# A change to a kernel

A Trainium2 kernel in raw Bass. Each change is traced through the code before it is run; then its result is given, and at the end why.

## The inputs

From the reference program:

~~~python
D_MODEL = 1024
BATCH = 1
SEQ = 512
DEPTH = 1
DEC_BATCH = 1
DEC_SEQ = 512
PAST_LEN = 128
MIX_WIDTH = D_MODEL
MLA_WIDTH = MIX_WIDTH // 2
POOL_WIDTH = MIX_WIDTH - MLA_WIDTH
N_HEADS = 8
QK_NOPE_DIM = 64
QK_ROPE_DIM = 32
QK_HEAD_DIM = QK_NOPE_DIM + QK_ROPE_DIM
V_HEAD_DIM = MLA_WIDTH // N_HEADS
Q_LORA_RANK = D_MODEL // 4
KV_LORA_RANK = D_MODEL // 8
ROPE_THETA = 10000.0
Q_BLOCK = 128
POOL_WINDOWS = (2, 4, 8, 16)
N_POOL_GROUPS = len(POOL_WINDOWS)
POOL_GROUP_DIM = POOL_WIDTH // N_POOL_GROUPS
IN_WIDTH = Q_LORA_RANK + KV_LORA_RANK + QK_ROPE_DIM + POOL_WIDTH
D_FF = 2816
CONV_WIDTH = 3
PLE_DIM = 256
EPS = 1e-6
kernel_name = 'hybrid_mla_pool_encoder'
_drawn_inputs = setup_inputs
def setup_inputs(seed: int = 0) -> dict:
    key = jax.random.key(seed)
    ks = jax.random.split(key, 24)
    f32 = jnp.float32
    def nrm(k, shape, fan_in):
        return jax.random.normal(k, shape, f32) * (fan_in ** -0.5)
    def gain(k, shape):
        return 1.0 + 0.05 * jax.random.normal(k, shape, f32)
    L = DEPTH
    return {
        'x_prompt': jax.random.normal(ks[0], (BATCH, SEQ, D_MODEL), f32),
        'x_sample': jax.random.normal(ks[1], (DEC_BATCH, DEC_SEQ, D_MODEL), f32),
        'p_prompt': jax.random.normal(ks[2], (DEPTH, BATCH, SEQ, PLE_DIM), f32),
        'p_sample': jax.random.normal(ks[3], (DEPTH, DEC_BATCH, DEC_SEQ, PLE_DIM), f32),
        'norm1': gain(ks[4], (L, D_MODEL)),
        'w_in': nrm(ks[5], (L, D_MODEL, IN_WIDTH), D_MODEL),
        'q_a_norm': gain(ks[6], (L, Q_LORA_RANK)),
        'w_q_b': nrm(ks[7], (L, Q_LORA_RANK, N_HEADS, QK_HEAD_DIM), Q_LORA_RANK),
        'kv_a_norm': gain(ks[8], (L, KV_LORA_RANK)),
        'w_kv_b': nrm(ks[9], (L, KV_LORA_RANK, N_HEADS, QK_NOPE_DIM + V_HEAD_DIM), KV_LORA_RANK),
        'pool_w': nrm(ks[10], (L, N_POOL_GROUPS, POOL_GROUP_DIM, POOL_GROUP_DIM), POOL_GROUP_DIM),
        'pool_scale': gain(ks[11], (L, POOL_WIDTH)),
        'w_out': nrm(ks[12], (L, MIX_WIDTH, D_MODEL), MIX_WIDTH),
        'norm2': gain(ks[13], (L, D_MODEL)),
        'w_up': nrm(ks[14], (L, D_MODEL, 2 * D_FF), D_MODEL),
        'conv_w': nrm(ks[15], (L, CONV_WIDTH, 2 * D_FF), CONV_WIDTH),
        'conv_b': 0.02 * jax.random.normal(ks[16], (L, 2 * D_FF), f32),
        'w_down': nrm(ks[17], (L, D_FF, D_MODEL), D_FF),
        'norm3': gain(ks[18], (L, D_MODEL)),
        'w_ple_gate': nrm(ks[19], (L, D_MODEL, D_MODEL), D_MODEL),
        'b_ple_gate': 0.02 * jax.random.normal(ks[20], (L, D_MODEL), f32),
        'w_ple_proj': nrm(ks[21], (L, PLE_DIM, D_MODEL), PLE_DIM),
        'final_norm': gain(ks[22], (D_MODEL,)),
    }
def setup_inputs(seed=0):
    import zlib
    import numpy as np
    out = dict(_drawn_inputs(seed))
    spreads = {}
    factors = {'q_a_norm': 8.0,
     'kv_a_norm': 8.0,
     'conv_b': 18.047,
     'norm3': 200.0,
     'b_ple_gate': 200.0,
     'pool_scale': 8.0,
     'norm2': 6.879,
     'p_prompt': 2.794,
     'p_sample': 2.796,
     'w_ple_gate': 3.976,
     'w_ple_proj': 2.785}
    for name, (base, spread) in spreads.items():
        noise = np.random.default_rng([zlib.crc32(name.encode()), seed]).standard_normal(out[name].shape)
        drawn = base * np.exp(spread * noise) if base else spread * noise
        out[name] = __import__('jax').numpy.asarray(drawn.astype(out[name].dtype))
    for name, factor in factors.items():
        out[name] = (out[name] * factor).astype(out[name].dtype)
    return out
~~~

## The kernel

This version passes the check below. Parts that the changes do not touch are left out, as marked.

~~~python
from contextlib import ExitStack
import numpy as np
import concourse.bass as bass
from concourse import mybir
F32 = mybir.dt.float32
F32R = mybir.dt.float32r
ACT = mybir.ActivationFunctionType
ALU = mybir.AluOpType
AX_X = mybir.AxisListType.X
P = 128
D = 1024
S = 512
NSEQ = 2
KT = D // P
TT = S // P
Q_RANK, KV_RANK, ROPE, NOPE, V_DIM, HEADS = 256, 128, 32, 64, 64, 8
HEAD = NOPE + ROPE
# ... lines 18 to 21 left out
FT = FF // P
NPAIR = FT // 2
EPS = 1e-6
LINE = 16
N1 = 4 * 2 * FT
N2, N3, GQ = N1 + KT, N1 + 2 * KT, N1 + 3 * KT
GKV, PSC, BG = GQ + 2, GQ + 3, GQ + 7
NPAR = BG + KT
T_IN, T_POOL, T_ATT, T_OUT = 0, 6, 9, 17
POOL_TILE = {3: 2, 2: 3, 1: 4, 0: 7}
MIX_BANK = (6, 7, 4, 5, 6, 7, 6, 7)
T_UP = T_OUT + NSEQ * KT
T_DN = T_UP
NU = 7 * NPAIR
T_GATE = T_DN + NU
DN_G = (0, None, 2, None, None, 1, None)
DN_S = (None, 1, None, 2, 0, None, 3)
DN_W = ((0, 0), None, (1, 0), None, None, None, (1, 1))
DN_T = (None, 3, None, 1, 0, 2, None)
DN_FRESH = (0, 1, 4)
DN_ADD = ((1, 4), (1, 0), (0, 4), (0, 4), (0, 0), (1, 4))
X3 = tuple((s, b + m) for s, b in ((1, 0), (0, 4), (0, 0), (1, 4)) for m in range(4))
# ... lines 44 to 49 stand in the diff
UP_SLOT = {"1": 0, "6": 1, "5": 2, "2": 3, "7": 0, "3": 1, "4": 2}
UP_COUNT = {"2": 1, "1": 2, "6": 3, "5": 4, "7": 5, "3": 6, "4": 7}
ENTRY = ("1", "5", "6", "2", "7", "3", "4")
PIECE = {"1": 0, "2": 4, "b": 8, "3": 12, "5": 16, "6": 20, "7": 24, "4": 28}
WHOLE_DONE = (1, 2, 4, 8)
def encoder(nc, x, p_in, w, y, consts):
    with ExitStack() as ctx:
        def sb(name, shape, dt=F32):
            return ctx.enter_context(nc.sbuf_tensor(name, shape, dt))
        def sem(name):
            return ctx.enter_context(nc.semaphore(name))
        par = sb("par", [P, LINE * -(-NPAR // LINE)])
        XT = sb("XT", [P, NSEQ * KT * S])
        XH = sb("XH", [P, NSEQ, KT, S], F32R)
        XL = sb("XL", [P, NSEQ, KT, S], F32R)
        XS = (1, 0)
        xt = XT[:, :].rearrange("p (s k t) -> p s k t", s=NSEQ, k=KT)
        R = sb("R", [P, NSEQ, S])
        ident = sb("ident", [P, P])
        ones = sb("ones", [P, P])
# ... lines 70 to 77 left out
        SF = sb("SF", [P, LINE * -(-5124 // LINE)])
# ... lines 79 to 84 left out
        xtok = [v.rearrange("p (a d) -> p a d", a=TT) for v in (SF[:, 0:TT * D], TL[:, 0:TT * D])]
        prow = XT[:, 4096 - 512:4096].rearrange("p (a d) -> p a d", a=4)
        SQ = SF[:, 0:1024].rearrange("p (s t) -> p s t", s=NSEQ)
        SQT = SF[:, 1024:1536]
        ub = SF[:, 1540:1540 + 2 * UB].rearrange("p (s t) -> p s t", s=NSEQ)
        w1, w2 = SF[:, 2596:2596 + UB], SF[:, 3124:3124 + UB]
        win = [(w1, w2), (TL[:, 4 * D - 2 * UB:4 * D - UB], TL[:, 4 * D - UB:4 * D])]
        tab_q, tab_k = SF[:, 4096:4608], SF[:, 4608:5120]
# ... lines 93 to 95 left out
        PB = [SF[:, 0:512], SF[:, 512:1024], SF[:, 4608:5120]]
        VB = [v.rearrange("p (k d) -> p k d", d=P) for v in (SF[:, 3072:4096], SF[:, 1536:2560])]
        QF = R
        QTMP = SQT
        DR = [SF[:, 2560:3072], diag[:, :, :].rearrange("p t q -> p (t q)")]
# ... lines 101 to 107 left out
        SG = SF[:, 0:2048].rearrange("p (f s t) -> p f s t", f=2, s=NSEQ)
        CV = SF[:, 2048:3072].rearrange("p (s t) -> p s t", s=NSEQ)
        M5C = SF[:, 3072:4096].rearrange("p (f t) -> p f t", f=2)
        E1 = SF[:, 4096:5120].rearrange("p (f t) -> p f t", f=2)
# ... lines 112 to 132 left out
        MOVE = {"1": (XH[:, 0, 0:4], XL[:, 0, 0:4]), "2": (XH[:, 0, 4:8], XL[:, 0, 4:8]),
                "5": (XH[:, 1, 0:4], XL[:, 1, 0:4]), "3": (XH[:, 1, 4:8], XL[:, 1, 4:8]),
# ... lines 135 to 139 left out
        PTR = SF[:, 2048:4096].rearrange("p (a t) -> p a t", a=4)
        GH, GL = flat_g[:, 0], flat_g[:, 1]
        sq3 = [SF[:, 2052:2564], SF[:, 2564:3076]]
        ptok = TL[:, 8 * D:10 * D].rearrange("p (s t d) -> p s t d", s=NSEQ, t=TT)
        PLR = SF[:, 3076:3588].rearrange("p (a k m) -> p a k m", a=2, k=2)
        GZ = SF[:, 3588:4612].rearrange("p (a t) -> p a t", a=2)
        GS = [SF[:, 4612:5124], SF[:, 1540:2052]]
# ... lines 147 to 152 left out
        ps = [ctx.enter_context(nc.psum_tensor(f"ps{b}", [P, 512], F32)) for b in range(8)]
# ... lines 154 to 173 left out
        consts_set, par_tr, par_copied = sem("consts_set"), sem("par_tr"), sem("par_copied")
        x_tr, x_hi, x_split, x_sq = sem("x_tr"), sem("x_hi"), sem("x_split"), sem("x_sq")
# ... lines 176 to 198 left out
        m_done, m_copied, m_summed = sem("m_done"), sem("m_copied"), sem("m_summed")
        tap1, tap0, conv_done, silu_done, g_ready = (sem(n) for n in (
            "tap1", "tap0", "conv_done", "silu_done", "g_ready"))
        cp_ready = sem("cp_ready")
        g_hi, g_lo, dn_tile, dn_ready, dn_free = (sem(n) for n in ("g_hi", "g_lo", "dn_tile", "dn_ready", "dn_free"))
        x3_sq, p_tr_ready, p_hi, p_lo = (sem(n) for n in ("x3_sq", "p_tr_ready", "p_hi", "p_lo"))
        pl_hi, pl_lo = sem("pl_hi"), sem("pl_lo")
        gate_ready, ple_ready, gz_ready, sig_ready, gp_ready, x4_ready = (sem(n) for n in (
            "gate_ready", "ple_ready", "gz_ready", "sig_ready", "gp_ready", "x4_ready"))
        f_tr, f_sq, f_sum, f_v, f_r, f_out = (sem(n) for n in ("f_tr", "f_sq", "f_sum", "f_v", "f_r", "f_out"))
        block = ctx.enter_context(nc.Block())
        def slot(n):
            return (n if n < T_GATE else n + 1) % 2
        def d_slot(n):
            return (n + 3) % 4
# ... lines 214 to 219 stand in the diff
            pe.matmul(out, wh, xh, start=first, stop=False, skip_group_check=skip)
            pe.matmul(out, wh, xl, start=False, stop=False, skip_group_check=skip)
            return pe.matmul(out, wl, xh, start=False, stop=last, skip_group_check=skip)
        def p_buf(v):
            return PB[v % 3]
        def s_bank(v):
            return ps[(2, 3, 1)[v % 3]]
        def kv_place(i):
            return (slot(T_ATT), 5) if i == 0 else (slot(T_ATT + 1), 0)
        def split_kv_hi(act, i, free, count):
            a, b = kv_place(i)
            act.wait_ge(free, count)
            act.activation(WH[:, a, b:b + 2, :].rearrange("p c (h d) -> p h c d", h=2),
                           WR[:, a, b:b + 2, :].rearrange("p h (c d) -> p h c d", c=2), ACT.Copy).then_inc(w_hi, 1)
        def split_kv_lo(dve, i, count):
# ... lines 235 to 240 left out
        def split_w_hi(act, n, free, count, cols=KT, base=0):
            if free is not None:
                act.wait_ge(free, count)
            act.activation(WH[:, slot(n), base:cols, :], WR[:, slot(n), base:cols, :], ACT.Copy).then_inc(w_hi, 1)
        def split_w_lo(dve, n, count, cols=KT, base=0):
            dve.wait_ge(w_hi, count + 1)
            dve.tensor_tensor(WL[:, slot(n), base:cols, :], WR[:, slot(n), base:cols, :],
                              WH[:, slot(n), base:cols, :].bitcast(F32), ALU.subtract).then_inc(w_lo, 1)
        def diff_pair(q):
# ... lines 250 to 254 left out
            return XH[:, s, 4, :], XL[:, s, 4, :]
# ... lines 256 to 282 left out
            else:
                done(eng.tensor_scalar(mean_u, mid, 1.0 / POOL_WINDOWS[g], 1.0, ALU.mult, ALU.mult))
                eng.wait_ge(chain[s], steps)
                done(eng.tensor_tensor(mean_u, mean_u, u[:, PAD:PAD + S], ALU.subtract))
            eng.wait_ge(chain[s], steps)
            eng.tensor_tensor(PD[:, s, g, 0:PAD], e0, u[:, PAD:2 * PAD], ALU.subtract)
            eng.tensor_tensor(PD[:, s, g, S - PAD:S], e1, u[:, S:S + PAD], ALU.subtract).then_inc(diff_ready[s], 1)
            eng.wait_ge(diff_ready[s], 4 - g)
            return steps
        def wtile(v):
            return v.rearrange("(k p) m -> p k m", p=P)
        @block.sync
        def _(sp):
            sp.dma_start(ident[:, :], consts["ident"]).then_inc(ident_in, 16)
            cols_in = [320, 256, 416 + 3 * P, 416 + 2 * P, 416 + P, 0, None, 128, 416]
# ... lines 298 to 309 stand in the diff
            load_in(2)
            sp.wait_ge(x_sq, 2 * TT)
            sp.dma_start(tab_q, consts["rope_q"]).then_inc(tabs_in, 16)
            sp.dma_start(tab_k, consts["rope_k"]).then_inc(tabs_in, 16)
            sp.dma_start(edge[:, :, :], consts["pool_edge"].partition_broadcast(P)).then_inc(edge_in, 16)
            sp.wait_ge(x_split, 2 * KT)
            load_in(3)
            for h in (1, 0):
                sp.dma_start(xt_dram[:, h * 4096:(h + 1) * 4096], XT[:, h * 4096:(h + 1) * 4096]).then_inc(xt_spilled[h], 16)
            for n in range(4, T_POOL):
                load_in(n)
            sp.wait_ge(w_lo, T_POOL - 1)
            sp.dma_start(WR[:, slot(T_POOL), 5:8, :], w["pool_w"][1:4].rearrange("g c d -> c g d")).then_inc(poolw_in, 16)
            for n in range(T_POOL + 1, T_ATT):
                load_in(n)
# ... lines 325 to 346 left out
            def store_x2(piece, s, a, b):
                cols = slice((XS[s] * KT + a) * S, (XS[s] * KT + b) * S)
# ... lines 349 to 437 left out
            def load_down(n):
                p, k = divmod(n, NPAIR)
# ... lines 440 to 447 left out
            def load_g(n):
                p, k = divmod(n, NPAIR)
# ... lines 450 to 466 left out
            for n in range(4, NU):
# ... lines 468 to 480 left out
                if n == 8:
                    sp.wait_ge(conv_done, 4 * FT)
                    sp.wait_ge(pt_out, 16)
                    sp.dma_start(SF[:, 2048:4096], pt_dram).then_inc(p_in_sem, 16)
# ... lines 485 to 500 left out
                    sp.wait_ge(p_lo, 4)
                sp.dma_start(PLR[:, k % 2], wtile(w["w_ple_proj"][:, m * P:(m + 1) * P])).then_inc(ple_in[k % 2], 16)
            for k in range(NSEQ * KT):
                gate_load(k)
                ple_load(k)
                if k == KT:
                    sp.wait_ge(dn_ready, 28)
                    sp.dma_start(gain_row, w["final_norm"].partition_broadcast(P)).then_inc(row_in, 16)
                if k == NSEQ * KT - 3:
                    store(0)
            store(1)
            for a in range(3):
                sp.wait_ge(out_done[a], 16 * ((NSEQ * TT + 2 - a) // 3))
        @block.tensor
        def _(pe):
# ... lines 516 to 524 stand in the diff
            def in_tile(a, s, kts=range(KT), fresh=False):
                n = a + (a >= T_POOL)
                for k in kts:
                    if fresh:
                        pe.wait_ge(x_split, s * KT + k + 1)
                    ins = mm3(pe, ps[2 * (a % 2) + s][:, :], WH[:, slot(n), k, :], WL[:, slot(n), k, :],
                              XH[:, s, k, :], XL[:, s, k, :], k == 0, k == KT - 1)
                    if k == KT - 1:
                        ins.then_inc(acc_ready, 1)
            def mix(q):
                g, s = 3 - q // 2, q % 2
                n = T_POOL if g else T_ATT
                pe.wait_ge(w_lo, n + 1)
                pe.wait_ge(d_lo, q + 1)
                if q >= 4:
                    pe.wait_ge(mix_hi, q - 3 if q < 6 else q - 1)
                elif q >= 2:
                    pe.wait_ge(c_applied, 2)
                else:
                    pe.wait_ge(v_ready, 2)
                hi, lo = diff_pair(q)
                ins = mm3(pe, ps[MIX_BANK[q]][:, :], WH[:, slot(n), 4 + g, :], WL[:, slot(n), 4 + g, :], hi, lo, True, True)
                ins.then_inc(mix_ready, 1)
            def sums(bank, s):
                for t in range(TT):
                    ins = pe.matmul(ps[bank][:, s * TT + t:s * TT + t + 1], SQ[:, s, t * P:(t + 1) * P], ones[:, 0:1],
                                    start=True, stop=True)
                return ins
            def spread(q, bank):
                pe.wait_ge(diag_ready, q + 1)
                pe.matmul(ps[bank][:, :], ones[:, :], diag[:, :, :], start=True, stop=True).then_inc(rb_ready, 1)
# ... lines 556 to 562 stand in the diff
            pe.transpose(ps[7][:, 0:88], prow[0:88, 0, :], ident[0:88, 0:88])
            pe.transpose(ps[7][:, 88:176], prow[0:88, 1, :], ident[0:88, 0:88])
            pe.wait_ge(gains_in, 16 * 6)
            rest = NPAR - N2
            pe.transpose(ps[7][:, 256:256 + rest], prow[0:rest, 2, :], ident[0:rest, 0:rest]).then_inc(par_tr, 1)
# ... lines 568 to 575 stand in the diff
                        mix(q)
                pe.wait_ge(w_lo, a + (a >= T_POOL) + 1)
                for s in range(NSEQ):
                    if a >= 2:
                        pe.wait_ge(acc_free, 2 * (a - 2) + s + 1)
                    if a == 7:
                        if s == 0:
                            in_tile(a, s, range(4))
                            pe.wait_ge(sq_ready, 4)
                            pe.wait_ge(v_ready, 3)
                            sums(6, 1).then_inc(ss_ready, 1)
                            in_tile(a, s, range(4, KT))
                            pe.wait_ge(mix_hi, 3)
                            spread(B_Q, 4)
                        else:
                            in_tile(a, s, range(6))
# ... lines 592 to 601 stand in the diff
                        mix(4)
                        mix(5)
                if a == 2:
                    pe.wait_ge(sq_ready, 2)
                    for s in range(NSEQ):
                        ins = sums(6, s)
                    ins.then_inc(ss_ready, 1)
                if a == 3:
                    pe.wait_ge(r_copied, 2)
                    spread(B_KV, 4)
                if a == 6:
                    pe.wait_ge(mix_hi, 5)
                    pe.wait_ge(sq_ready, 3)
                    sums(6, 0).then_inc(ss_ready, 1)
            def project_q(i, j, free, count):
                s, h = divmod(j, 2)
# ... lines 618 to 633 left out
            def values(i, s):
# ... lines 635 to 638 left out
                elif i >= 2:
# ... lines 640 to 649 left out
            def scores(i, u):
                j, t = divmod(u, TT)
                s, h = divmod(j, 2)
# ... lines 653 to 670 left out
            def weigh(i, s, ks):
                if ks[0] == 0:
# ... lines 673 to 676 left out
                    for h in range(2):
                        ins = pe.matmul(ps[7][h * V_DIM:(h + 1) * V_DIM, :], ones[:, 0:V_DIM], DR[h], start=True, stop=True)
# ... lines 679 to 689 left out
            def pair(i, last):
                for u in range(4 * TT):
# ... lines 692 to 694 left out
                    elif not last:
# ... lines 696 to 757 left out
            def out_tile(s, i, c, fresh=False, first=False):
                n = T_OUT + s * KT + c
                pe.wait_ge(w_lo, i * 4 + (n + 1))
                if not fresh:
                    pe.wait_ge(x2_ready, i * 4 + (s * KT + c - 3))
                for e, k in enumerate([4, 5, 6, 7, 0, 1, 2, 3]):
# ... lines 764 to 767 left out
                    ins = mm3(pe, ps[c][:, :], WH[:, slot(n), k, :], WL[:, slot(n), k, :],
                              XH[:, s, k, :], XL[:, s, k, :], e == 0, e == KT - 1)
# ... lines 770 to 778 left out
            for m in range(KT):
                out_tile(0, m // 4, m % 4, fresh=m < 4, first=m == 0)
# ... lines 781 to 788 left out
            for m in range(KT):
# ... lines 790 to 794 left out
                if m == 1:
                    spread(B_X2, 4)
            def product(kind, f, k_slot, ks=range(4), fresh=False):
                hi, lo = MOVE[kind]
                wh, wl = up_w(WH, k_slot), up_w(WL, k_slot)
                for k in ks:
                    if fresh:
# ... lines 802 to 806 left out
            def whole(c, ks=range(KT)):
                s, val = divmod(c, 2)
                pe.wait_ge(uw_lo, 7 if val else 3)
                pe.wait_ge(x2_ready, KT + c + 5)
                for k in ks:
                    pe.wait_ge(b_lo, KT * s + k + 1)
                    hi, lo = (XH[:, s, k, :], XL[:, s, k, :]) if s == 0 or k >= 4 else (v[:, k, :] for v in MOVE["b"])
# ... lines 814 to 816 left out
            def entry(kind):
# ... lines 818 to 825 left out
                product(kind, 1, idx % 4, fresh=True)
# ... lines 827 to 843 left out
            def down(n):
                p, k = divmod(n, NPAIR)
# ... lines 846 to 848 left out
                for m in range(4):
                    if k == 0:
                        if p < 2:
                            pe.wait_ge(conv_done, 4 * FT - 4 * (1 - p))
                        elif p == 2:
# ... lines 854 to 865 left out
            for t in range(TT):
                pe.matmul(ps[6][:, TT + t:TT + t + 1], SQ[:, 1, t * P:(t + 1) * P], ones[:, 0:1], start=True, stop=False)
                ins = pe.matmul(ps[6][:, TT + t:TT + t + 1], SQT[:, t * P:(t + 1) * P], ones[:, 0:1], start=False, stop=True)
            ins.then_inc(ss_ready, 1)
            whole(0, range(2, KT))
            spread(B_X2 + 1, 5)
# ... lines 872 to 886 left out
            spread(B_X3, 7)
            def gate(k):
                s, m = divmod(k, KT)
# ... lines 890 to 895 left out
                for a in range(KT):
                    if m == 0:
                        pe.wait_ge(b_lo, 32 + X3_AT[s, a] + 1)
                    ins = mm3(pe, ps[4 + c][:, :], WH[:, slot(n), a, :], WL[:, slot(n), a, :],
                              XH[:, s, a, :], XL[:, s, a, :], a == 0, a == KT - 1)
# ... lines 901 to 910 left out
            def turn_x4(s, tiles=range(TT)):
                for t in tiles:
                    for h in range(2):
# ... lines 914 to 916 left out
                        for f in range(4):
                            ins = pe.transpose(f_bank(g)[:, f * P:(f + 1) * P],
                                               xt[:, XS[s], 4 * h + f, t * P:(t + 1) * P], ident[:, :])
# ... lines 920 to 929 left out
            spread(B_X3 + 1, 3)
# ... lines 931 to 939 left out
            pe.wait_ge(x4_ready, 2 * KT)
            turn_x4(1)
        @block.scalar
        def _(act):
            act.dma_start(prow[0:KT, 3, :], w["norm1"].rearrange("(k p) -> k p", p=P)).then_inc(norm1_in, 16)
            small = [("norm2", 8), ("norm3", 8), ("q_a_norm", 2), ("kv_a_norm", 1), ("pool_scale", 4),
                     ("b_ple_gate", 8)]
            r = 0
            for name, k in small:
                act.dma_start(prow[r:r + k, 2, :], w[name].rearrange("(k p) -> k p", p=P)).then_inc(gains_in, 16)
                r += k
            taps = [w["conv_w"][k] for k in range(3)] + [w["conv_b"]]
            for k in range(4):
                h = (k % 2) * 44
                act.dma_start(prow[h:h + 44, k // 2, :], taps[k].rearrange("(k p) -> k p", p=P)).then_inc(taps_in, 16)
# ... lines 955 to 961 stand in the diff
                    if s + t:
# ... lines 963 to 979 stand in the diff
                act.activation(R[:, q % 2, :], ps[bank][:, :], ACT.Copy).then_inc(r_copied, 1)
            def c_split(c, s):
                act.activation(CHL[:, 0, c, s, :], cs[:, c, s, :], ACT.Copy).then_inc(c_hi, 1)
            def diff_hi(q):
                g, s = 3 - q // 2, q % 2
                act.wait_ge(diff_ready[s], 4 - g)
                if q == 6:
                    act.wait_ge(acc_ready, 16)
                act.activation(diff_pair(q)[0], PD[:, s, g, :], ACT.Copy).then_inc(d_hi, 1)
            def mix_out(q):
                g, s = 3 - q // 2, q % 2
                act.wait_ge(mix_ready, q + 1)
                act.activation(PD[:, s, g, :] if g else XH[:, s, 4, :], ps[MIX_BANK[q]][:, :], ACT.Copy,
                               scale=par[:, PSC + g:PSC + g + 1]).then_inc(mix_hi, 1)
            def keep(q):
                g, s = 3 - q // 2, q % 2
                act.wait_ge(mix_hi, q + 1)
                act.activation(XH[:, s, 4 + g, :], PD[:, s, g, :], ACT.Copy).then_inc(keep_hi, 1)
# ... lines 998 to 1001 left out
            copy_r(B_X, 4)
            copy_r(B_X + 1, 5)
            for s in range(NSEQ):
                act.wait_ge(kr_ready, s + 1)
                for h in range(2):
                    act.activation(KH[NOPE:HEAD, s, h, :], SQ[NOPE:HEAD, s, :], ACT.Copy).then_inc(kr_hi, 1)
# ... lines 1008 to 1037 left out
            def k_split(i, s):
# ... lines 1039 to 1042 left out
                for h in range(2):
                    act.activation(KH[0:NOPE, s, h, :], ps[bank][h * NOPE:(h + 1) * NOPE, :], ACT.Copy).then_inc(k_hi, 1)
            def q_split(i, j):
                s, h = divmod(j, 2)
# ... lines 1047 to 1049 left out
                act.activation(QH[0:HEAD, s, h, :], QF[0:HEAD, j % 2, :], ACT.Copy).then_inc(q_hi, 1)
            def values(i, s):
# ... lines 1052 to 1054 left out
                act.activation(VB[i % 2][:, s * TT:(s + 1) * TT, :],
                               ps[7 if i else 4 + s][:, :].rearrange("p (k d) -> p k d", k=TT), ACT.Copy).then_inc(v_copied, 1)
# ... lines 1057 to 1063 left out
            def turned(i, u):
                j, t = divmod(u, TT)
# ... lines 1066 to 1071 left out
                act.activation(PT[:, (j + 2) % 4, :, t * P:(t + 1) * P],
                               ps[4 + u % 2][:, :].rearrange("p (k q) -> p k q", k=TT), ACT.Copy).then_inc(pt_ready, 1)
            def row_scale(i, s):
# ... lines 1075 to 1077 left out
                act.activation(RB[:, :], ps[7][:, :], ACT.Copy).then_inc(rr_copied, 1)
            def output(i, s):
                act.wait_ge(o_norm, i * 2 + s + 1)
                act.activation(XH[:, s, i, :], RB[:, :], ACT.Copy).then_inc(o_hi, 1)
            def pair(i, last):
                for u in range(4 * TT):
# ... lines 1084 to 1086 left out
                    elif not last:
# ... lines 1088 to 1176 left out
            def piece_hi(out, raw, free, count):
                act.wait_ge(free, count)
                act.activation(out, raw, ACT.Copy).then_inc(b_hi, 1)
            def up_hi(raw, free, count, slot_free, slot_count, k_slot):
                act.wait_ge(free, count)
                act.wait_ge(slot_free, slot_count)
                act.activation(up_w(WH, k_slot), raw, ACT.Copy).then_inc(uw_hi, 1)
            for m in range(KT):
                ring_hi(T_OUT + m + 2, 0, wo_ready, m + 1)
                if m == 3:
                    for a in range(4):
                        act.wait_ge(p_tr_ready, a + 1)
                        act.activation(PTS[:, a, :], ps[4 + a][:, :], ACT.Copy).then_inc(p_hi, 1)
            for m in range(KT - 2):
                ring_hi(T_OUT + KT + m + 2, 0, wo_ready, KT + m + 1)
                if m < 2:
                    for r in range(2):
                        act.wait_ge(raw_in[0][r], 32)
                    act.activation(EWH[:, m], RAWE[:, m], ACT.Copy).then_inc(uw_hi, 3 + m)
                if m >= 2:
                    for k in range(2 * m - 4, 2 * m - 2):
                        piece_hi(XH[:, 0, k, :], xt[:, XS[0], k, :], t_ready, k + 1)
# ... lines 1199 to 1203 left out
            act.activation(SQT, xt[:, XS[1], KT - 1, :], ACT.Square).then_inc(x_sq, 1)
            up_hi(quarter(1, 1), raw_in[1][1], 32, wo_ready, 2 * KT, 3)
            def copy_m1(i, f, steady=True):
# ... lines 1207 to 1209 left out
                act.activation(E1[:, f, :], ps[4 * f][:, :], ACT.Copy).then_inc(m_copied, 1 if steady else 2)
            def copy_m5(i, f, steady=True):
# ... lines 1212 to 1214 left out
                act.activation(M5C[:, f, :], ps[4 * f + 2][:, :], ACT.Copy).then_inc(m_copied, 1 if steady else 2)
            def taps_of(q, val, f):
                return col[:, CP + 2 * (2 * q + val) + f:CP + 2 * (2 * q + val) + f + 1]
            def centre(out, bank, val, f):
                act.activation(out, ps[4 * f + bank][:, :], ACT.Identity, scale=taps_of(1, val, f), bias=taps_of(3, val, f)).then_inc(tap1, 1)
# ... lines 1220 to 1245 left out
            for k in range(KT):
                piece_hi((MOVE["b"][0][:, k, :] if k < 4 else XH[:, 1, k, :]), xt[:, XS[1], k, :], t_ready, KT + k + 1)
            for k in range(4):
                piece_hi(XH[:, 1, k, :], xt[:, XS[0], k, :], t_ready, 2 * KT + k + 1)
            copy_m1(0, 1, False)
            up_hi(quarter(1, 2), ws_ready, 4, m_done, entry_at("1"), 0)
            for k in range(4):
                piece_hi(MOVE["6"][0][:, k, :], xt[:, XS[0], k, :], t_ready, 2 * KT + 4 + k + 1)
# ... lines 1254 to 1257 left out
            for k in range(4):
                piece_hi(MOVE["7"][0][:, k, :], xt[:, XS[1], k, :], tp_ready, k + 1)
            up_hi(quarter(1, 3), raw_in[1][1], 32, m_done, entry_at("6"), 2)
            whole_centre(1)
            for k in range(4):
                piece_hi(MOVE["4"][0][:, k, :], xt[:, XS[0], 4 + k, :], t4_ready, k + 1)
# ... lines 1264 to 1306 left out
            def down_w(n):
# ... lines 1308 to 1312 left out
                act.activation(up_w(WH, d_slot(n)), up_w(WR, d_slot(n)), ACT.Copy).then_inc(w_hi, 1)
            def down_g(n):
# ... lines 1315 to 1319 left out
                act.activation(GH[:, n % 4, :], AR[:, n % 4, :], ACT.Copy).then_inc(g_hi, 1)
# ... lines 1321 to 1339 left out
            def m1_copy(m):
                act.wait_ge(dn_ready, m + 1)
                act.activation(M1C[:, m, :], ps[m][:, :], ACT.Copy).then_inc(m_copied, 1)
            def x3_hi_of(j):
                s, m = X3[j]
                act.wait_ge(dn_free, X3_ADDED[j])
                act.activation(XH[:, s, m, :], xt[:, XS[s], m, :], ACT.Copy,
                               scale=par[:, N3 + m:N3 + m + 1]).then_inc(b_hi, 1)
# ... lines 1348 to 1351 left out
                act.activation(sq3[j % 2], xt[:, XS[s], m, :], ACT.Square).then_inc(x3_sq, 1)
            def p_high(s):
                act.wait_ge(p_in_sem, 48)
                for k in range(2):
                    act.activation(PH[:, k, s, :], PTR[:, 2 * s + k, :], ACT.Copy).then_inc(p_hi, 1)
# ... lines 1357 to 1360 left out
            for n in range(4, NU):
                down_w(n)
                down_g(n)
                p, k = divmod(n, NPAIR)
# ... lines 1365 to 1377 left out
            def ple_hi(k, free, count):
                act.wait_ge(ple_in[k % 2], 16 * (k // 2 + 1))
                act.wait_ge(free, count)
                act.activation(PLH[:, k % 2], PLR[:, k % 2], ACT.Copy).then_inc(pl_hi, 1)
            def gate(k):
# ... lines 1383 to 1388 left out
                act.activation(GS[k % 2], GZ[:, k % 2, :], ACT.Sigmoid, bias=par[:, BG + m:BG + m + 1]).then_inc(sig_ready, 1)
# ... lines 1390 to 1408 left out
            gate(KT)
            gate(KT + 1)
            finish([0, 1])
            gate(KT + 2)
            gate(KT + 3)
            finish([2, 3])
            for k in range(KT + 4, 2 * KT):
                gate(k)
            finish(range(TT, 2 * TT))
        @block.vector
        def _(dve):
            def f32(v):
                return v.bitcast(F32)
            dve.memset(ones[:, :], 1.0).then_inc(consts_set, 1)
            dve.memset(col[:, HALF:HALF + 8], -0.5).then_inc(consts_set, 1)
# ... lines 1424 to 1443 stand in the diff
            def diagonal(q, cols):
                dve.wait_ge(col_ready, cols)
                if q:
                    dve.wait_ge(rb_ready, q)
                for t in range(TT):
                    ins = dve.tensor_scalar(diag[:, t, :], ident[:, :], col[:, R_COL + 4 * q + t:R_COL + 4 * q + t + 1], None, ALU.mult)
# ... lines 1450 to 1455 stand in the diff
                dve.memset(ub[:, s, 0:PAD], 0.0)
                ins = dve.memset(ub[:, s, PAD + S:UB], 0.0)
            ins.then_inc(pads_zero, 1)
            dve.wait_ge(tabs_in, 32)
            def times_r(n, s, out):
                dve.wait_ge(r_copied, s + 1)
                dve.wait_ge(acc_ready, 2 * n + s + 1)
                return dve.tensor_tensor(out, ps[2 * (n % 2) + s][:, :], R[:, s, :], ALU.mult).then_inc(acc_free, 1)
            def mix_low(q):
                s = q % 2
                dve.wait_ge(mix_hi, q + 1)
                dve.scalar_tensor_tensor(XL[:, s, 4, :], ps[MIX_BANK[q]][:, :], par[:, PSC:PSC + 1],
                                         f32(XH[:, s, 4, :]), ALU.mult, ALU.subtract).then_inc(mix_lo, 1)
            def latent(a, c, s):
                times_r(a, s, cs[:, c, s, :])
                dve.wait_ge(acc_free, 2 * a + s + 1)
            def pooled(a, s, done):
                if done:
                    dve.wait_ge(diff_ready[s], done)
                times_r(a, s, ub[:, s, PAD:PAD + S])
            def apply(c, s, gain, bank):
                dve.scalar_tensor_tensor(cs[:, c, s, :], cs[:, c, s, :], par[:, gain:gain + 1], ps[bank][:, :],
                                         ALU.mult, ALU.mult).then_inc(c_applied, 1)
            def latent_low(c, s, count):
                dve.wait_ge(c_hi, count)
                dve.tensor_tensor(CHL[:, 1, c, s, :], cs[:, c, s, :], f32(CHL[:, 0, c, s, :]), ALU.subtract).then_inc(c_lo, 1)
# ... lines 1482 to 1488 stand in the diff
                        dve.wait_ge(acc_free, s + 1)
                        if s:
                            dve.wait_ge(kr_ready, s)
                        dve.tensor_tensor(SQT[NOPE:HEAD, :], kr[HEAD:P, :], tab_k[HEAD:P, :], ALU.mult).then_inc(kr_step, 1)
                        dve.tensor_tensor(SQ[NOPE:HEAD, s, :], kr[NOPE:HEAD, :], tab_k[NOPE:HEAD, :], ALU.mult).then_inc(kr_step, 1)
                        dve.wait_ge(kr_step, 2 * s + 2)
                        dve.tensor_tensor(SQ[NOPE:HEAD, s, :], SQ[NOPE:HEAD, s, :], SQT[NOPE:HEAD, :], ALU.add).then_inc(kr_ready, 1)
                    for s in range(NSEQ):
                        for h in range(2):
                            dve.wait_ge(kr_hi, 2 * s + h + 1)
                            dve.tensor_tensor(KL[NOPE:HEAD, s, h, :], SQ[NOPE:HEAD, s, :], f32(KH[NOPE:HEAD, s, h, :]),
                                              ALU.subtract).then_inc(kr_done, 1)
            dve.wait_ge(xt_spilled[1], 16)
            for s in range(NSEQ):
                latent(1, 2, s)
            split_w_lo(dve, 3, 3)
# ... lines 1505 to 1510 left out
            split_w_lo(dve, 4, 4)
# ... lines 1512 to 1517 left out
            split_w_lo(dve, 5, 5)
# ... lines 1519 to 1522 left out
            split_w_lo(dve, T_POOL, T_POOL, base=5)
# ... lines 1524 to 1528 left out
            split_w_lo(dve, 7, 7)
# ... lines 1530 to 1532 left out
            split_w_lo(dve, 8, 8)
            latent(6, 1, 1)
            split_w_lo(dve, T_ATT, T_ATT, cols=5)
# ... lines 1536 to 1575 left out
            def q_low(i, j):
                s, h = divmod(j, 2)
# ... lines 1578 to 1593 left out
            def output(i, s):
                dve.wait_ge(o_hi, i * 2 + s + 1)
                dve.tensor_tensor(XL[:, s, i, :], RB[:, :], f32(XH[:, s, i, :]), ALU.subtract).then_inc(o_lo, 1)
            def pair(i, last):
                for u in range(4 * TT):
                    if u + 2 < 4 * TT:
                        maximum(i, u + 2)
                    elif not last:
# ... lines 1602 to 1613 left out
                    if i == 0:
# ... lines 1615 to 1626 left out
                        if u == 5:
                            split_w_lo(dve, T_ATT, T_ATT + 2, cols=4)
# ... lines 1629 to 1642 left out
                    else:
                        if u == 2:
                            rotate(i, 3)
                        if u == 3:
                            split_w_lo(dve, T_ATT, i * 2 + (T_ATT + 2), cols=KT if last else 4)
                        if u == 4:
                            q_low(i, 3)
                        if u == 5:
                            if last:
                                split_w_lo(dve, T_ATT + 1, i * 2 + (T_ATT + 3))
# ... lines 1653 to 1685 left out
            def add_out(s, m):
                dve.wait_ge(wo_ready, s * KT + m + 1)
                dve.tensor_tensor(xt[:, XS[s], m, :], xt[:, XS[s], m, :], ps[m % 4][:, :], ALU.add).then_inc(x2_ready, 1)
            def norm_x2(s, m):
# ... lines 1690 to 1692 left out
                dve.scalar_tensor_tensor(xt[:, XS[s], m, :], xt[:, XS[s], m, :], par[:, N2 + m:N2 + m + 1], ps[4 + s][:, :],
# ... lines 1694 to 1704 left out
            for h in range(2):
                dve.wait_ge(xt_back[2 * XS[0] + h], 16)
            for m in range(KT):
                add_out(0, m)
                split_w_lo(dve, T_OUT + m + 2, T_OUT + m + 2)
            for h in range(2):
                dve.wait_ge(xt_back[2 * XS[1] + h], 16)
            for m in range(KT):
                add_out(1, m)
                if m < KT - 2:
                    split_w_lo(dve, T_OUT + KT + m + 2, T_OUT + KT + m + 2)
# ... lines 1716 to 1721 left out
                if 2 <= m < 6:
                    for k in range(2 * m - 4, 2 * m - 2):
                        norm_x2(0, k)
                    for k in range(2 * m - 4, 2 * m - 2):
                        piece_lo("12"[k // 4], k % 4, xt[:, XS[0], k, :])
# ... lines 1727 to 1733 left out
            def low_x2(m):
                if m == 0:
                    dve.wait_ge(pt_out, 16)
                piece_lo("b3"[m // 4], m % 4, xt[:, XS[1], m, :])
            def sum_t1(k):
                dve.wait_ge(t_ready, KT + k + 1)
                dve.wait_ge(b_lo, PIECE["1"] + k + 1)
                dve.tensor_tensor(xt[:, XS[0], k, :], xt[:, XS[1], k, :], xt[:, XS[0], k, :], ALU.subtract).then_inc(t_ready, 1)
            def sum_t2(k):
                dve.wait_ge(t_ready, 2 * KT + k + 1)
                dve.wait_ge(b_lo, PIECE["5"] + k + 1)
                dve.tensor_tensor(xt[:, XS[0], k, :], xt[:, XS[1], 4 + k, :], xt[:, XS[0], k, :], ALU.subtract).then_inc(t_ready, 1)
            def sum_t3(k):
                dve.wait_ge(b_lo, PIECE["b"] + k + 1)
                dve.tensor_tensor(xt[:, XS[1], k, :], xt[:, XS[1], 4 + k, :], xt[:, XS[1], k, :], ALU.subtract).then_inc(tp_ready, 1)
# ... lines 1749 to 1752 left out
            for k in range(4):
# ... lines 1754 to 1756 left out
                else:
                    piece_lo("5", k - 2, xt[:, XS[0], k - 2, :])
            for k in range(4):
                sum_t2(k)
                if k < 2:
                    piece_lo("5", 2 + k, xt[:, XS[0], 2 + k, :])
                else:
                    piece_lo("6", k - 2, xt[:, XS[0], k - 2, :])
# ... lines 1765 to 1795 left out
            for k in range(4):
                sum_t3(k)
                if k < 2:
                    piece_lo("6", 2 + k, xt[:, XS[0], 2 + k, :])
                else:
                    if k == 2:
                        up_lo(quarter(1, 2), 0, 12)
                    piece_lo("7", k - 2, xt[:, XS[1], k - 2, :])
            add_u2(0, 1, False)
            piece_lo("7", 2, xt[:, XS[1], 2, :])
            add_v(0, 1, False)
            up_lo(s1_buf(0), 1, 13)
            piece_lo("7", 3, xt[:, XS[1], 3, :])
# ... lines 1809 to 1812 left out
            for k in range(2):
                piece_lo("4", k, xt[:, XS[0], 4 + k, :])
            up_lo(quarter(1, 3), 2, 14)
            for k in range(2, 4):
                piece_lo("4", k, xt[:, XS[0], 4 + k, :])
# ... lines 1818 to 1903 left out
            def add_down(j):
                g, m = divmod(j, 4)
# ... lines 1906 to 1912 left out
                elif m == 0:
                    dve.wait_ge(xt_back[2 * XS[s] + base // 4], 32)
                dve.tensor_tensor(xt[:, XS[s], base + m, :], xt[:, XS[s], base + m, :], ps[4 * (1 - g % 2) + m][:, :],
                                  ALU.add).then_inc(dn_free, 1)
            def x3_low(j):
                s, m = X3[j]
                dve.wait_ge(b_hi, 32 + j + 1)
                dve.scalar_tensor_tensor(XL[:, s, m, :], xt[:, XS[s], m, :], par[:, N3 + m:N3 + m + 1], f32(XH[:, s, m, :]),
# ... lines 1921 to 1925 left out
            for n in range(4, NU):
                down_wl(n)
                down_gl(n)
                p, k = divmod(n, NPAIR)
# ... lines 1930 to 1943 left out
            split_w_lo(dve, T_GATE, T_GATE)
# ... lines 1945 to 1947 left out
            def gate(k):
                s, m = divmod(k, KT)
# ... lines 1950 to 1954 left out
                if k + 2 < 2 * KT:
                    split_w_lo(dve, T_GATE + k + 2, T_GATE + k + 2)
# ... lines 1957 to 1960 left out
                dve.tensor_tensor(xt[:, XS[s], m, :], xt[:, XS[s], m, :], GS[c], ALU.add).then_inc(x4_ready, 1)
# ... lines 1962 to 1988 left out
            split_w_lo(dve, T_GATE + 1, T_GATE + 1)
# ... lines 1990 to 2009 left out
        def _(pool):
# ... lines 2011 to 2021 left out
            pool.wait_ge(consts_set, 2)
            root(B_X, 8, 1)
# ... lines 2024 to 2032 left out
            def keep_low(q):
                g, s = 3 - q // 2, q % 2
                pool.wait_ge(keep_hi, q // 2 + 3 * s + 1)
                pool.tensor_tensor(XL[:, s, 4 + g, :], PD[:, s, g, :], XH[:, s, 4 + g, :].bitcast(F32), ALU.subtract).then_inc(keep_lo, 1)
# ... lines 2037 to 2108 left out
            def squares(s, m, ready, count, done):
                pool.wait_ge(ready, count)
                pool.tensor_tensor(SQT, xt[:, XS[s], bass.ds(m, 1), :], xt[:, XS[s], bass.ds(m, 1), :], ALU.mult).then_inc(sq_mul, 1)
                pool.wait_ge(sq_mul, done)
                pool.tensor_tensor(SQ[:, s, :], SQ[:, s, :], SQT, ALU.add).then_inc(sq_sum, 1)
                pool.wait_ge(sq_sum, done)
# ... lines 2115 to 2117 left out
            def place_taps(i, first=False):
                if not first:
                    pool.wait_ge(conv_done, i * 8)
                pool.tensor_copy(col[:, CP:CP + 16].rearrange("p (k f) -> p k f", f=2),
                                 par[:, 0:N1].rearrange("p (k f) -> p k f", f=FT)[:, :, bass.ds(i * 2, 2)]).then_inc(cp_ready, 1)
# ... lines 2123 to 2125 left out
            with pool.Fori(0, KT) as m:
                squares(0, m, x2_ready, m + 1, m + 1)
# ... lines 2128 to 2135 left out
            with pool.Fori(0, KT - 1) as m:
                squares(1, m, x2_ready, m + (KT + 1), m + (KT + 1))
            root(B_X2 + 1, 4, 6)
            pool.wait_ge(b_lo, PIECE["7"] + 4)
            for k in range(4):
                pool.tensor_tensor(xt[:, XS[0], 4 + k, :], xt[:, XS[0], 4 + k, :], xt[:, XS[0], k, :], ALU.subtract).then_inc(t4_ready, 1)
# ... lines 2142 to 2214 left out
def _constants():
# ... lines 2216 to 2219 left out
    scale = np.float32(HEAD ** -0.5)
    rope_k = np.concatenate([np.ones((NOPE, S), np.float32), cos, sin])
# ... lines 2222 to 2225 left out
    return {"ident": np.eye(P, dtype=np.float32), "rope_k": rope_k, "rope_q": rope_k * scale, "pool_edge": edge}
# ... lines 2227 to 2243 left out
~~~

## The check

Each version is built for the chip and then run in the instruction-level simulator with its race detector on. The run must end, and the outputs must be finite and agree with the reference within bounds. A version can fail by a data race, a semaphore race, a deadlock, NaN or inf, wrong values, a read of memory that it has not written, or a refusal by the build. The simulator fills memory that was never written with NaN and refuses most reads of bytes that still belong to an earlier tile. The race detector takes semaphore waits and drains, with what follows from them, as order. Queue order serves between TensorE's matmuls and transposes, except in the row-tile case below; on another engine it does not order a compute instruction's write after an earlier compute instruction's read, whatever the distance. It also counts as data races, when nothing orders them, two engines on one PSUM bank and 32-partition quadrant, reads included; two matmuls from different row tiles of one tiling mode into one bank and quadrant; and two Pool instructions in which different Q7 cores both read or both write the same 16 partitions, the cores being counted from each operand's start partition. A wait on an engine's compute instruction covers its earlier compute instructions. Most reads of SBUF or PSUM bytes last written under another tensor's name are refused, padding included.

## Change 1, to the kernel above

~~~diff
--- before.py
+++ after.py
@@ -44,6 +44,7 @@
 X3_AT = {v: j for j, v in enumerate(X3)}
 X3_ADDED = tuple(b + m for b in (5, 13, 17, 21) for m in range(4))
 B_X, B_KV, B_Q, B_X2, B_X3 = 0, 2, 4, 6, 8
+ACT_TURNED = (1, 3, 5, 7, 9)
 BANK = {"1": 0, "2": 0, "6": 1, "7": 1, "4": 1, "5": 2, "3": 2}
 FRESH = ("1", "6", "5")
 STEADY = ("1", "6", "5", "2", "7", "3", "4")
@@ -214,6 +215,8 @@
         def unit_done(n):
             p, k = divmod(n, NPAIR)
             return (dn_ready, 4 * p + 4) if k == NPAIR - 1 else (dn_tile, n - p + 1)
+        def x_bank(u):
+            return ps[(4, 5, 6, 2, 3)[u % 5]]
         def f_bank(g):
             return ps[[2, 3, 6, 7, 2, 3, 6, 7, 2, 3, 6, 7, 0, 1, 4, 5][g]]
         def mm3(pe, out, wh, wl, xh, xl, first, last, skip=False):
@@ -298,12 +301,18 @@
             def load_x(s, q):
                 cols = slice(q * 2 * P, (q + 1) * 2 * P)
                 sp.dma_start(xtok[s][:, :, cols], x[s].rearrange("(t p) d -> p t d", p=P)[:, :, cols]).then_inc(x_in[s * TT + q], 16)
-            for q in range(4):
-                load_x(0, q)
-            for n in range(2):
+            def first_in(n):
                 sp.dma_start(WR[:, n, :, :], wtile(w["w_in"][:, cols_in[n]:cols_in[n] + P])).then_inc(win_in[n], 16)
-                load_x(1, 2 * n)
-                load_x(1, 2 * n + 1)
+            load_x(0, 0)
+            load_x(0, 1)
+            first_in(0)
+            load_x(0, 2)
+            load_x(0, 3)
+            load_x(1, 0)
+            load_x(1, 1)
+            first_in(1)
+            load_x(1, 2)
+            load_x(1, 3)
             def load_in(n):
                 sp.wait_ge(w_lo, n - 1)
                 sp.dma_start(WR[:, slot(n), :, :], wtile(w["w_in"][:, cols_in[n]:cols_in[n] + P])).then_inc(win_in[slot(n)], 16)
@@ -516,9 +525,9 @@
             def x_unit(u):
                 s, f = divmod(u, KT)
                 pe.wait_ge(x_in[s * TT + f // 2], 16)
-                if u >= 3:
-                    pe.wait_ge(x_split, u - 2)
-                b = ps[4 + u % 3]
+                if u >= 5:
+                    pe.wait_ge(x_split, u - (3 if u - 5 in ACT_TURNED else 4))
+                b = x_bank(u)
                 for t in range(TT):
                     ins = pe.transpose(b[:, t * P:(t + 1) * P], xtok[s][:, t, f * P:(f + 1) * P], ident[:, :])
                 ins.then_inc(x_tr, 1)
@@ -556,7 +565,7 @@
             pe.wait_ge(ident_in, 16)
             pe.wait_ge(norm1_in, 16)
             pe.transpose(ps[7][:, 0:KT], prow[0:KT, 3, :], ident[0:KT, 0:KT]).then_inc(par_tr, 1)
-            for u in range(KT):
+            for u in range(5):
                 x_unit(u)
             pe.wait_ge(taps_in, 16 * 4)
             pe.wait_ge(par_copied, 1)
@@ -568,8 +577,11 @@
             pe.wait_ge(w_lo, 1)
             for k in range(KT):
                 in_tile(0, 0, [k], fresh=True)
-                x_unit(KT + k)
-            in_tile(0, 1, fresh=True)
+                x_unit(5 + k)
+            for k in range(KT):
+                in_tile(0, 1, [k], fresh=True)
+                if k < 3:
+                    x_unit(KT + 5 + k)
             for a in range(1, 8):
                 if a == 6:
                     for q in range(4):
@@ -592,10 +604,12 @@
                             pe.wait_ge(mix_hi, 4)
                             spread(B_Q + 1, 5)
                             in_tile(a, s, range(6, KT))
+                    elif (a, s) in ((1, 1), (2, 0)):
+                        in_tile(a, s, range(6 if s else 2))
+                        spread(B_X + 1 - s, 5 - s)
+                        in_tile(a, s, range(6 if s else 2, KT))
                     else:
                         in_tile(a, s)
-                    if a == 1:
-                        spread(B_X + s, 4 + s)
                     if a == 4 and s == 1:
                         spread(B_KV + 1, 5)
                     if a == 6 and s == 0:
@@ -955,7 +969,9 @@
             def x_unit(u):
                 s, f = divmod(u, KT)
                 act.wait_ge(x_tr, u + 1)
-                act.activation(XH[:, s, f, :], ps[4 + u % 3][:, :], ACT.Copy, scale=par[:, N1 + f:N1 + f + 1]).then_inc(x_hi, 1)
+                act.activation(XH[:, s, f, :], x_bank(u)[:, :], ACT.Copy, scale=par[:, N1 + f:N1 + f + 1]).then_inc(x_hi, 1)
+                if u in ACT_TURNED:
+                    act.activation(xt[:, XS[s], f, :], x_bank(u)[:, :], ACT.Copy)
             def squares(s):
                 for t in range(TT):
                     act.wait_ge(x_in[s * TT + t], 16)
@@ -963,17 +979,19 @@
                         act.wait_ge(x_sq, s * TT + t)
                     act.activation(SF[:, 4096:5120], xtok[s][:, t, :], ACT.Square,
                                    accum_out=col[:, SSX + s * TT + t:SSX + s * TT + t + 1]).then_inc(x_sq, 1)
+            act.wait_ge(consts_set, 1)
+            act.activation(SF[:, 4096:4097], ones[:, 0:1], ACT.Copy)
             act.wait_ge(par_copied, 1)
-            for u in range(KT):
+            for u in range(3):
                 x_unit(u)
             act.wait_ge(win_in[0], 16)
             act.wait_ge(rot_done, 2)
             split_w_hi(act, 0, None, 0)
-            squares(0)
-            for u in range(KT, 2 * KT):
+            for u in range(3, 2 * KT):
                 x_unit(u)
             act.wait_ge(win_in[1], 16)
             split_w_hi(act, 1, None, 0)
+            squares(0)
             squares(1)
             def copy_r(q, bank):
                 act.wait_ge(rb_ready, q + 1)
@@ -1424,20 +1442,32 @@
             dve.wait_ge(par_tr, 1)
             dve.tensor_copy(par[:, N1:N2], ps[7][:, 0:KT]).then_inc(par_copied, 1)
             dve.wait_ge(par_copied, 1)
-            def x_unit(u):
+            def x_turned(u):
+                s, f = divmod(u, KT)
+                dve.wait_ge(x_tr, u + 1)
+                dve.tensor_copy(xt[:, XS[s], f, :], x_bank(u)[:, :])
+            def x_low(u):
                 s, f = divmod(u, KT)
                 dve.wait_ge(x_hi, u + 1)
-                dve.tensor_copy(xt[:, XS[s], f, :], ps[4 + u % 3][:, :])
-                dve.scalar_tensor_tensor(XL[:, s, f, :], ps[4 + u % 3][:, :], par[:, N1 + f:N1 + f + 1],
+                dve.scalar_tensor_tensor(XL[:, s, f, :], x_bank(u)[:, :], par[:, N1 + f:N1 + f + 1],
                                          f32(XH[:, s, f, :]), ALU.mult, ALU.subtract).then_inc(x_split, 1)
-            for u in range(KT):
-                x_unit(u)
+            for u in range(3):
+                if u not in ACT_TURNED:
+                    x_turned(u)
+                x_low(u)
+            x_turned(4)
             split_w_lo(dve, 0, 0)
+            for u in range(3, KT):
+                if u not in ACT_TURNED and u != 4:
+                    x_turned(u)
+                x_low(u)
             dve.wait_ge(par_tr, 2)
             dve.tensor_copy(par[:, 0:N1], ps[7][:, 0:N1])
             dve.tensor_copy(par[:, N2:NPAR], ps[7][:, 256:256 + NPAR - N2]).then_inc(par_copied, 1)
             for u in range(KT, 2 * KT):
-                x_unit(u)
+                if u not in ACT_TURNED:
+                    x_turned(u)
+                x_low(u)
             split_w_lo(dve, 1, 1)
             def mean(out, total, n, done=None):
                 dve.tensor_scalar(out, total, 1.0 / n, EPS, ALU.mult, ALU.add).then_inc(done, 1)
@@ -1450,6 +1480,7 @@
                 ins.then_inc(diag_ready, 1)
             dve.wait_ge(x_sq, 2 * TT)
             mean(col[:, V_COL:V_COL + 8], col[:, SSX:SSX + 8], D, v_ready)
+            split_w_lo(dve, 2, 2)
             diagonal(B_X, 1)
             diagonal(B_X + 1, 1)
             for s in range(NSEQ):
@@ -1482,7 +1513,6 @@
             chained = 0
             for n in range(1):
                 if n == 0:
-                    split_w_lo(dve, 2, 2)
                     for s in range(NSEQ):
                         kr = (w1, w2)[s][:, 0:S]
                         times_r(n, s, kr)
~~~

### Trace

1. The diff, hunk by hunk.
- Hunk 1 adds `ACT_TURNED = (1, 3, 5, 7, 9)`.
- Hunk 2 adds `x_bank(u)`, which rotates banks 4, 5, 6, 2, 3.
- Hunk 3 reorders the SP loads of `xtok` and of `WR` tiles 0 and 1.
- Hunk 4 changes the PE `x_unit` wait to `x_split` at `u - 3` or `u - 4`, and its bank.
- Hunks 5 and 6 issue units 0 to 4 first, 5 to 12 inside tile (0,0), and 13 to 15 inside tile (0,1).
- Hunk 7 puts the two `B_X` spreads in the middle of tiles (1,1) and (2,0).
- Hunks 8 and 9 give ACT a second copy from `x_bank(u)` to `xt` for the turned units, a one-column activation into `SF[:, 4096:4097]`, and later `squares`.
- Hunk 10 divides the DVE unit into `x_turned` (waits `x_tr`) and `x_low` (waits `x_hi`).
- Hunks 11 and 12 move `split_w_lo(dve, 2, 2)` ahead of the diagonals.

2. Does the bank reuse by PE wait for every reader? Unit 5 takes bank 4 after unit 0, with `x_split >= 1`. Unit 6 takes bank 5 after unit 1. Since 1 is in `ACT_TURNED`, it waits for 3. `x_low(2)` follows `x_hi >= 3`, and the ACT instruction behind that comes after the turned copy of unit 1. Unit 9 takes bank 3 after unit 4, with wait 5; DVE issued `x_turned(4)` before `x_low(4)`. Unit 14 takes bank 3 after turned unit 9, with wait 11. Unit 15 takes bank 4 after unit 10, with wait 11. Each reuse is therefore ordered after the old bank's readers.

3. Can the new order deadlock? PE issues units 0 to 4 without an `x_split` wait. ACT does units 0 to 2 and then w_hi for tile 0. DVE does lows 0 to 2, then `x_turned(4)` on `x_tr >= 5`, which PE has reached, then w_lo for tile 0. PE at k=0 needs `x_split` 1. At k=3 unit 8 needs 5, and unit 4 is already transposed. At k=7 unit 12 needs 9, that is unit 8, issued at k=3. In tile (0,1), k=1, unit 14 needs 11, and unit 10 was issued at k=5. DVE's `par_tr >= 2` comes from transposes issued before tile 0. No cycle appears here.

4. Do banks 2 and 3 collide with tile a=1, which writes `ps[2]` and `ps[3]` without an `acc_free` wait? Units 13 and 14 were their last users. `in_tile(0, 1, [7], fresh=True)` waits `x_split >= 16`, which covers their ACT and DVE reads. Spreads into banks 4 and 5 come later still, and the open accumulations in banks 3 and 0 are in other banks than the spread outputs.

5. The moved `split_w_lo(dve, 2, 2)` waits `w_hi >= 3`. The ACT lines 998 to 1001 are left out. In the passing version DVE did this split before producing `kr_ready`, and ACT waits for `kr_ready` straight after the two `copy_r` calls. Nothing printed between those calls and that wait splits tile 2, so the split must stand before `copy_r(B_X, 4)`. The move therefore makes no cycle through `diag_ready`, as far as the printed lines show.

6. The extra ACT write to `SF[:, 4096:4097]` reads `ones` after `consts_set >= 1`, the first DVE memset. A later write to the same bytes is `squares(0)`. Between them ACT waits `x_tr >= 6`; PE unit 5 waits `x_split >= 1`, and DVE's low 0 waits `x_hi >= 1`, an ACT instruction after the small write. That chain orders the two writes.

7. Are the new `xt` writes safe against `prow`, which is columns 3584 to 4095 of `XT`? That is `xt[:, 0, 7]`, written only by unit 15 after `x_tr >= 16`. PE's parameter transposes precede it in queue order. ACT's turned units write `xt[:, 1, 1/3/5/7]` and `xt[:, 0, 1]`. The spill waits `x_split >= 16`, behind `x_hi` 16, which covers them.

8. Who reads one bank at once within a unit? The old DVE unit waited `x_hi >= u + 1` before both of its reads, so ACT's read of the bank had finished. In the new code, for u=0, ACT runs `act.wait_ge(x_tr, u + 1)` and then reads `x_bank(0)` = `ps[4]` over 128 partitions for `XH`. DVE runs `dve.wait_ge(x_tr, u + 1)` and then `dve.tensor_copy(xt[:, XS[s], f, :], x_bank(u)[:, :])`, also from `ps[4]` and all four quadrants. Both are released by the same `x_tr` value 1 (ACT has also waited `par_copied >= 1`, which comes before DVE's copy on DVE). Neither waits for the other. The Trainium skill's PSUM page says that ScalarE and VectorE accesses to one bank and quadrant collide, reads against reads included.

9. Could some other chain order them? DVE's waits before the copy of unit 0 are `par_tr`, `par_copied` and `x_tr`, and none comes from ACT's unit 0 read. ACT's waits are `consts_set`, `par_copied` and `x_tr`, none of which follows DVE's copy. The pair is open. The same holds for u=2, for u=4 (bank 3), and for a later unit such as 15 in bank 4.

10. The turned units have the mirror image. For u=1, ACT's first read of `ps[5]` increments `x_hi` to 2, and its second read of `ps[5]`, into `xt`, carries no increment. DVE's `x_low(1)` waits `x_hi >= 2` and reads `ps[5]` too. ACT's second read is unordered with it, since only `x_hi` 3 would cover that read. Units 3, 5, 7 and 9 repeat it. The wait `u - 3` on PE protects only the next transpose, not this pair.

11. Values: every reader takes the same finished transposes and writes distinct SBUF bytes, so the arithmetic itself is unchanged. The spreads keep q and bank pairs (0, 4) and (1, 5), matching `copy_r(B_X, 4)` and `copy_r(B_X + 1, 5)`.

12. Weighing: the slot, deadlock and ordering checks close, but steps 8 and 10 leave ACT and DVE on the same bank and quadrants with no order, starting at the very first unit on every run. The check counts reads in such pairs. The forecast is a PSUM bank conflict, first met on `ps[4]` for unit 0 or on `ps[5]` for unit 1.

Verdict before the run: it fails with a data race (chance of passing: 4 in 100).

### Result

The version failed with a data race.

~~~text
PsumBankConflict: PSUM bank conflict (core 0): Activation READ(ps4) and the earlier DVE READ(ps4) both use PSUM bank 4, partitions 0-31, and nothing orders them: the earlier instruction is DVE instruction #4 and engine Activation is only synchronized with DVE instructions through #3.
Prior Instruction I-7006 : DVE TensorCopy wait:S[x_tr]>=1 out=[dt.float32@XT_set+4096:[[8192, 128], [1, 512]]] in=[dt.float32@ps4_set:[[512, 128], [1, 512]]] 
Current Instruction I-5142 : ACT Activation wait:S[x_tr]>=1 out=[dt.float32r@XH_set:[[8192, 128], [1, 512]]] in=[dt.float32@ps4_set:[[512, 128], [1, 512]], 0, dt.float32@par_set+176:[[224, 128], [1, 1]], 0] func=ActivationFunctionType.Copy  update:S[x_hi]++1
~~~

## Trying a fix

Steps 8 and 9 found the reported pair: both printed instructions wait only `x_tr` >= 1 and read `ps4`; DVE instruction #4 is the copy in `x_turned(0)`, while Activation is synchronized only through #3. Step 10's mirror pair needs the turned copy ahead of the `x_hi` increment.

~~~diff
--- before.py
+++ after.py
@@ -970,7 +970,7 @@
                 s, f = divmod(u, KT)
                 act.wait_ge(x_tr, u + 1)
-                act.activation(XH[:, s, f, :], x_bank(u)[:, :], ACT.Copy, scale=par[:, N1 + f:N1 + f + 1]).then_inc(x_hi, 1)
                 if u in ACT_TURNED:
                     act.activation(xt[:, XS[s], f, :], x_bank(u)[:, :], ACT.Copy)
+                act.activation(XH[:, s, f, :], x_bank(u)[:, :], ACT.Copy, scale=par[:, N1 + f:N1 + f + 1]).then_inc(x_hi, 1)
             def squares(s):
                 for t in range(TT):
@@ -1445,5 +1445,5 @@
             def x_turned(u):
                 s, f = divmod(u, KT)
-                dve.wait_ge(x_tr, u + 1)
+                dve.wait_ge(x_hi, u + 1)
                 dve.tensor_copy(xt[:, XS[s], f, :], x_bank(u)[:, :])
             def x_low(u):
@@ -1456,8 +1456,7 @@
                     x_turned(u)
                 x_low(u)
-            x_turned(4)
             split_w_lo(dve, 0, 0)
             for u in range(3, KT):
-                if u not in ACT_TURNED and u != 4:
+                if u not in ACT_TURNED:
                     x_turned(u)
                 x_low(u)
~~~

Every ACT read of a unit's bank now ends by `x_hi` = u + 1, and every DVE read waits for that count, so both pairs close. Unit 4's copy joins the loop, so `split_w_lo(dve, 0, 0)` gains no wait on ACT units 3 and 4. PE reuse waits still cover all readers, and unit 8's need of `x_split` 5 closes without a cycle. The main risk is the moved tile 2 split against left-out ACT lines. Chance of passing: 85 in 100.

The patched version passed the check.

The run confirms the patched version in the simulator, the plain `u - 3` or `u - 4` waits included; it was not run on a chip. The patch cures both pairs. It gives up DVE's `xt` copy beside ACT's read and the early copy of unit 4; the turned copies stay on ACT. The `u - 3` wait now asks for one unit more than needed, and `u - 4` would do. No run tested the ACT swap alone.

## Why change 1 failed

The deciding rule stands in the check and in the Trainium skill's PSUM page: two engines on one bank and 32-partition quadrant need an order, reads included. Before the change the old DVE unit's wait for `x_hi >= u + 1` gave that order, since ACT read each bank once and raised `x_hi` with that read.

On a chip the page reports `PSUM_COLLISION` and mostly wrong data for colliding ScalarE and VectorE reads. Whether these reads would overlap in time was not run.

The trace in hindsight. Step 8 decided it, and step 9 ruled out other chains. Step 10's second pair is real in the printed code and absent from the patched version, but no run shows it alone. Step 5 inferred the place of ACT's tile 2 split from left-out lines. The patched version keeps the moved `split_w_lo(dve, 2, 2)`, the spreads, the load order and the small ACT write to `SF[:, 4096:4097]`, so its pass settles the doubts of steps 4, 5 and 6 for the simulator, and that of step 7 in the repaired form. Step 2's bank reuse is settled only in the repaired form, where the turned copy comes before the `x_hi` increment and `u - 3` asks for more than is needed. Step 3's freedom from deadlock is likewise settled only there, where unit 4's copy comes after the split.

To carry over. When a change splits a PSUM reader off its old wait or adds a second read of a bank, check that every ScalarE access and every VectorE access to the same bank and 32-partition quadrant are ordered one way or the other, for instance by a wait on a semaphore raised by the earlier access or by a later compute instruction of its engine. It is not enough that both follow the matmul or transpose.
